# A change to a kernel

A Trainium2 kernel in Tile. Each change is traced through the code before it is run; then its result is given, and at the end why.

## The reference

~~~python
import jax, jax.numpy as jnp
from jax import lax
import numpy as np
D_MODEL = 2048
BATCH = 1
SEQ = 512
DEPTH = 1
GRID_W = 64
MIX_WIDTH = D_MODEL
CONV_WIDTH = MIX_WIDTH // 2
NA_HEADS = 16
NA_HEAD_DIM = (MIX_WIDTH - CONV_WIDTH) // NA_HEADS
NA_WIDTH = NA_HEADS * NA_HEAD_DIM
CONV_KERNEL = 31
WIN_ROWS_MAX = 8
WIN_COLS = 16
D_FF = 4 * D_MODEL
IN_COLS = 2 * CONV_WIDTH + 3 * NA_WIDTH
RMS_EPS = 1e-6
LN_EPS = 1e-5
NEG_INF = -1e30
kernel_name = "hybrid_conv_natten_encoder"
def rms_norm(x, g):
    xf = x.astype(jnp.float32)
    y = xf * lax.rsqrt(jnp.mean(xf * xf, axis=-1, keepdims=True) + RMS_EPS)
    return (y * g.astype(jnp.float32)).astype(x.dtype)
def layer_norm(x, g, b):
    xf = x.astype(jnp.float32)
    mu = jnp.mean(xf, axis=-1, keepdims=True)
    xc = xf - mu
    var = jnp.mean(xc * xc, axis=-1, keepdims=True)
    y = xc * lax.rsqrt(var + LN_EPS) * g.astype(jnp.float32) + b.astype(jnp.float32)
    return y.astype(x.dtype)
def conformer_conv_group(a, gate, w_dw, b_dw, ln_g, ln_b):
    u = a * jax.nn.sigmoid(gate)
    u = lax.conv_general_dilated(
        u, w_dw[:, None, :].astype(u.dtype),
        window_strides=(1,),
        padding=[(CONV_KERNEL // 2, CONV_KERNEL // 2)],
        dimension_numbers=("NWC", "WIO", "NWC"),
        feature_group_count=CONV_WIDTH,
    ) + b_dw.astype(u.dtype)
    return jax.nn.silu(layer_norm(u, ln_g, ln_b))
def neighbourhood_attention_group(q, k, v, rpb):
    B, T, _ = q.shape
    rows = T // GRID_W
    kr = min(WIN_ROWS_MAX, rows)
    r = np.arange(rows)
    c = np.arange(GRID_W)
    row_start = np.clip(r - kr // 2, 0, rows - kr)
    row_idx = row_start[:, None] + np.arange(kr)[None, :]
    col_start = np.clip(c - WIN_COLS // 2, 0, GRID_W - WIN_COLS)
    col_mask = (c[None, :] >= col_start[:, None]) & (c[None, :] < col_start[:, None] + WIN_COLS)
    dr = row_idx - r[:, None] + (WIN_ROWS_MAX - 1)
    dc = np.clip(c[None, :] - c[:, None], -(WIN_COLS - 1), WIN_COLS - 1) + (WIN_COLS - 1)
    bias = rpb[:, dr[:, None, :, None], dc[None, :, None, :]].astype(jnp.float32)
    def to_grid(t):
        return t.reshape(B, rows, GRID_W, NA_HEADS, NA_HEAD_DIM)
    qg, kg, vg = to_grid(q), to_grid(k), to_grid(v)
    k_rows = kg[:, row_idx]
    v_rows = vg[:, row_idx]
    s = jnp.einsum("brwhd,brkvhd->bhrwkv", qg, k_rows,
                   preferred_element_type=jnp.float32) * (NA_HEAD_DIM ** -0.5)
    s = jnp.where(col_mask[:, None, :], s + bias, NEG_INF)
    p = jax.nn.softmax(s.reshape(B, NA_HEADS, rows, GRID_W, kr * GRID_W), axis=-1)
    p = p.reshape(s.shape).astype(v.dtype)
    o = jnp.einsum("bhrwkv,brkvhd->brwhd", p, v_rows)
    return o.reshape(B, T, NA_WIDTH)
def setup_inputs(seed: int = 0) -> dict:
    key = jax.random.key(seed)
    ks = jax.random.split(key, 16)
    f32 = jnp.float32
    x = jax.random.normal(ks[0], (BATCH, SEQ, D_MODEL), f32)
    w_in = jax.random.normal(ks[1], (DEPTH, D_MODEL, IN_COLS), f32) * D_MODEL ** -0.5
    w_dw = jax.random.normal(ks[2], (DEPTH, CONV_KERNEL, CONV_WIDTH), f32) * CONV_KERNEL ** -0.5
    b_dw = jax.random.normal(ks[3], (DEPTH, CONV_WIDTH), f32) * 0.01
    conv_ln_g = 1.0 + 0.05 * jax.random.normal(ks[4], (DEPTH, CONV_WIDTH), f32)
    conv_ln_b = 0.01 * jax.random.normal(ks[5], (DEPTH, CONV_WIDTH), f32)
    rpb = 0.02 * jax.random.normal(ks[6], (DEPTH, NA_HEADS, 2 * WIN_ROWS_MAX - 1, 2 * WIN_COLS - 1), f32)
    w_out = jax.random.normal(ks[7], (DEPTH, MIX_WIDTH, D_MODEL), f32) * MIX_WIDTH ** -0.5
    w_up = jax.random.normal(ks[8], (DEPTH, D_MODEL, D_FF), f32) * D_MODEL ** -0.5
    w_down = jax.random.normal(ks[9], (DEPTH, D_FF, D_MODEL), f32) * D_FF ** -0.5
    pre_mix_g = 1.0 + 0.05 * jax.random.normal(ks[10], (DEPTH, D_MODEL), f32)
    post_mix_g = 1.0 + 0.05 * jax.random.normal(ks[11], (DEPTH, D_MODEL), f32)
    pre_mlp_g = 1.0 + 0.05 * jax.random.normal(ks[12], (DEPTH, D_MODEL), f32)
    post_mlp_g = 1.0 + 0.05 * jax.random.normal(ks[13], (DEPTH, D_MODEL), f32)
    return {"x": x, "w_in": w_in, "w_dw": w_dw, "b_dw": b_dw, "conv_ln_g": conv_ln_g,
            "conv_ln_b": conv_ln_b, "rpb": rpb, "w_out": w_out, "w_up": w_up, "w_down": w_down,
            "pre_mix_g": pre_mix_g, "post_mix_g": post_mix_g, "pre_mlp_g": pre_mlp_g,
            "post_mlp_g": post_mlp_g}
def reference(x, w_in, w_dw, b_dw, conv_ln_g, conv_ln_b, rpb, w_out, w_up, w_down,
              pre_mix_g, post_mix_g, pre_mlp_g, post_mlp_g):
    splits = [CONV_WIDTH, 2 * CONV_WIDTH, 2 * CONV_WIDTH + NA_WIDTH, 2 * CONV_WIDTH + 2 * NA_WIDTH]
    for l in range(DEPTH):
        h = rms_norm(x, pre_mix_g[l])
        proj = h @ w_in[l]
        a, gate, q, k, v = jnp.split(proj, splits, axis=-1)
        yc = conformer_conv_group(a, gate, w_dw[l], b_dw[l], conv_ln_g[l], conv_ln_b[l])
        ya = neighbourhood_attention_group(q, k, v, rpb[l])
        mix = jnp.concatenate([yc, ya], axis=-1) @ w_out[l]
        x = x + rms_norm(mix, post_mix_g[l])
        h = rms_norm(x, pre_mlp_g[l])
        f = jnp.square(jax.nn.relu(h @ w_up[l])) @ w_down[l]
        x = x + rms_norm(f, post_mlp_g[l])
    return x
_drawn_inputs = setup_inputs
def setup_inputs(seed=0):
    import zlib
    import numpy as np
    out = dict(_drawn_inputs(seed))
    spreads = {}
    factors = {'b_dw': 4.321, 'conv_ln_b': 7.182, 'rpb': 8.0}
    for name, (base, spread) in spreads.items():
        noise = np.random.default_rng([zlib.crc32(name.encode()), seed]).standard_normal(out[name].shape)
        drawn = base * np.exp(spread * noise) if base else spread * noise
        out[name] = __import__('jax').numpy.asarray(drawn.astype(out[name].dtype))
    for name, factor in factors.items():
        out[name] = (out[name] * factor).astype(out[name].dtype)
    return out
~~~

## The kernel

This version passes the check below. Parts that the changes do not touch are left out, as marked.

~~~python
from contextlib import ExitStack
import numpy as np
import concourse.bass as bass
import concourse.tile as tile
from concourse import mybir
from concourse._compat import with_exitstack
from concourse.masks import make_identity
F32 = mybir.dt.float32
F32R = mybir.dt.float32r
AF = mybir.ActivationFunctionType
ALU = mybir.AluOpType
AX = mybir.AxisListType
P = 128
T = 512
D = 2048
KT = D // P
F = 4 * D
CW = 1024
HEADS = 16
HD = 64
GW = 64
ROWS = T // GW
CK = 31
TAPPAD = CK // 2
WC = 16
RMS_EPS = 1e-6
LN_EPS = 1e-5
# ... lines 28 to 42 stand in the diff
    sb = ctx.enter_context(tc.tile_pool(name="sb", bufs=1))
    psp = ctx.enter_context(tc.tile_pool(name="ps", bufs=1, space=bass.MemoryType.PSUM))
    ctx.enter_context(tc.manual_schedule())
    Ah = sb.tile([P, KT, T], F32R, name="Ah")
    Al = sb.tile([P, KT, T], F32R, name="Al")
    M = sb.tile([P, 16, T], F32, name="M")
    S = sb.tile([P, 12, T], F32R, name="S")
    U = sb.tile([P, 2560], F32R, name="U")
    X = [sb.tile([P, D], F32, name=f"X{j}") for j in range(4)]
    G = sb.tile([P, D], F32, name="G")
    WR = [sb.tile([P, 1024], F32, name=f"WR{i}") for i in range(3)]
    WH = [sb.tile([P, 512], F32R, name=f"WH{i}") for i in range(4)]
    WL = [sb.tile([P, 512], F32R, name=f"WL{i}") for i in range(4)]
    PRM = sb.tile([P, PK], F32, name="PRM")
    ident = sb.tile([P, P], F32, name="ident")
    ones = sb.tile([P, 1], F32, name="ones")
    rb = sb.tile([P, T], F32, name="rb")
    junk = sb.tile([P, T], F32, name="junk")
    sm = sb.tile([P, 64], F32, name="sm")
    B = [psp.tile([P, 512], F32, name=f"B{i}") for i in range(8)]
    g1c = PRM[:, 0:16]
    g2c = PRM[:, 16:32]
    bdw = PRM[:, 32:40]
# ... lines 66 to 72 stand in the diff
    tmp = [X[0][:, 1344:1888], X[1][:, 1344:1888], X[3][:, 384:928], X[3][:, 928:1472]]
    up = [X[3][:, 1472:2016], G[:, 0:544], G[:, 544:1088], G[:, 1088:1632]]
    tl = [t[:, 0:T] for t in tmp]
    UH = [S[:, i, :] for i in range(8)]
    UL = [S[:, 8 + i, :] for i in range(4)] + [U[:, 512 * i:512 * i + 512] for i in range(4)]
    QH = [S[:, 0, :], S[:, 1, :]]
    QL = [S[:, 2, :], S[:, 3, :]]
    KH = [S[:, 4, :], S[:, 5, :]]
    KL = [S[:, 6, :], S[:, 7, :]]
    VH = [S[:, 8 + j // 2, 256 * (j % 2):256 * (j % 2) + 256] for j in range(4)]
    VL = [S[:, 10 + j // 2, 256 * (j % 2):256 * (j % 2) + 256] for j in range(4)]
    PTH = U[:, 0:1280]
    PTL = U[:, 1280:2560]
    f = lambda ap: ap.bitcast(F32)
    act = nc.scalar.activation
    V = nc.vector
    mm = nc.tensor.matmul
    clk = {"pe": 0.0, "dve": 0.0}
    def dv(c):
        clk["dve"] += c
# ... lines 93 to 132 stand in the diff
            if q["g"] is None:
                copy(h, raw)
                V.tensor_tensor(l, raw, f(h), ALU.subtract)
            else:
                copy(h, raw, q["g"])
                V.scalar_tensor_tensor(l, raw, q["g"], f(h), ALU.mult, ALU.subtract)
            dv(0.6 * q["w"] / 512)
            prepped[0] += 1
            if prepped[0] == len(pieces) or pieces[prepped[0]]["blk"] != q["blk"]:
                ensure_loaded(q["blk"] + 3)
    for kind, gi in SEQ:
# ... lines 144 to 158 stand in the diff
            k0 = 0
            if c == 0 and g == 0:
                steps.append(dict(kind="up0", c=c, g=g, k=3, p=fp, n=16, cost=10.4))
                k0 = 4
            for k in range(k0, 16):
                steps.append(dict(kind="up", c=c, g=g, k=k, p=fp + k, n=16, cost=2.6))
        for nb in range(4):
            last = c == NCH - 1 and nb == 3
            fp = add_pieces(8, 2, 512, res=([Ah[:, i, :] for i in range(8)], [Al[:, i, :] for i in range(8)]) if last else None)
            if last:
                for j in range(4):
                    steps.append(dict(kind="dseq", c=c, nb=nb, j=j, k=j, p=fp, n=4, cost=5.2))
            else:
                for k in range(8):
                    steps.append(dict(kind="down", c=c, nb=nb, k=k, p=fp + k, n=8, cost=2.6))
    nblk = blk
    assert tuple(wst.shape) == (nblk, P, 1024)
    vt = []
    t = 0.0
    for s in steps:
        vt.append(t)
        t += s["cost"] / 2.6
    vt.append(t)
    def at(v):
        i = 0
        while vt[i] < v - 1e-6:
            i += 1
        return i
    def first(kind, **kw):
        for i, s in enumerate(steps):
            if s["kind"] == kind and all(s[a] == b for a, b in kw.items()):
                return i
        raise KeyError(kind)
    bg_pe, bg = {}, {}
    def on_pe(v, fn):
        bg_pe.setdefault(at(v), []).append(fn)
    def on(v, fn):
        bg.setdefault(at(v), []).append(fn)
    def rstd(ss, n, scale, eps, col):
        v = sm[:, col + 4:col + 4 + n]
        s_ = sm[:, col + 8:col + 8 + n]
        r = sm[:, col:col + n]
        V.tensor_scalar(v, ss, scale, eps, ALU.mult, ALU.add)
        act(s_, v, AF.Sqrt)
        V.reciprocal(r, s_)
        V.tensor_tensor(s_, r, r, ALU.mult)
        V.tensor_tensor(s_, s_, v, ALU.mult)
        V.tensor_scalar(s_, s_, -0.5, 1.5, ALU.mult, ALU.add)
        V.tensor_tensor(r, r, s_, ALU.mult)
        dv(0.5)
        return r
    def bcast(r4, bank):
        for j in range(4):
            mm(B[bank][:, P * j:P * j + P], r4[:, j:j + 1].to_broadcast([P, P]), ident, start=True, stop=True)
    def colsum(src, bank):
        for j in range(4):
# ... lines 215 to 224 stand in the diff
        while a_done[0] <= min(k, KT - 1):
            i = a_done[0]
            copy(Ah[:, i, :], M[:, i, :], g1c[:, i:i + 1])
# ... lines 228 to 258 stand in the diff
    on(13, attn_setup)
    queue = []
    def grc(ap):
        return ap.rearrange("p (g r c) -> p g r c", g=8, r=8)
    def nat(ap):
        return ap.rearrange("p (r g c) -> p g r c", r=8, g=8)
    def evac_ag(gi):
        for i in range(4):
            V.tensor_tensor(tl[i], B[i], rb, ALU.mult)
            dv(0.6)
        for i in range(2):
            act(tl[2 + i], tl[2 + i], AF.Sigmoid)
        us = [up[2 * (gi % 2) + i] for i in range(2)]
        for i in range(2):
            nc.gpsimd.tensor_tensor(nat(us[i][:, TAPPAD:TAPPAD + T]), grc(tl[i]), grc(tl[2 + i]), ALU.mult)
        for d in range(CK):
            for i in range(2):
                j = 2 * gi + i
                src = us[i][:, d:d + T]
                if d == 0:
                    queue.append((0.35, lambda j=j, src=src: V.tensor_scalar(
                        M[:, j, :], src, wdw[:, j, 0:1], bdw[:, j:j + 1], ALU.mult, ALU.add)))
# ... lines 281 to 286 stand in the diff
        acc, sq = M[:, 14, :], M[:, 15, :]
        mub = up[0][:, 0:T]
# ... lines 289 to 298 stand in the diff
            else:
                t = rot[j % 3]
                act(t, M[:, j, :], AF.Square)
                nc.gpsimd.tensor_tensor(sq, sq, t, ALU.add)
        def center(j):
            V.tensor_tensor(M[:, j, :], M[:, j, :], mub, ALU.subtract)
            sqr(j)
        def fin(j):
# ... lines 307 to 327 stand in the diff
            dv(0.6)
        if gi < 3:
            split_qk()
    def split_qk():
        hs = QH + KH
        ls = QL + KL
        for i in range(4):
            copy(hs[i], tl[i])
            V.tensor_tensor(ls[i], tl[i], f(hs[i]), ALU.subtract)
# ... lines 337 to 350 stand in the diff
            V.scalar_tensor_tensor(VL[j], B[j][:, 0:256], r1[:, j:j + 1], f(VH[j]), ALU.mult, ALU.subtract)
            dv(0.4)
    def load_raw(h):
        nc.gpsimd.dma_start(RAW[h % 2], rawb[h])
    def make_comb(h):
        r = RAW[h % 2]
        win = bass.AP(tensor=r.tensor, offset=r.offset, ap=[list(r.ap[0]), [64, 3], [1, 256]])
        nc.gpsimd.tensor_tensor(comb.rearrange("p (a b) -> p a b", a=3), win,
                                mask.rearrange("p (a b) -> p a b", a=3), ALU.add)
    def windows(pp):
        return bass.AP(tensor=pp.tensor, offset=pp.offset + 64, ap=[list(pp.ap[0]), [320, 4], [1, 256]])
    def att_scores(h):
        hl = h % 4
        pr, o = hl // 2, 64 * (hl % 2)
        for half in range(2):
            bank = B[4 + half]
            for sl, b in enumerate(((1, 0), (3, 2))[half]):
                dst = bank[:, 256 * sl:256 * sl + 256]
                tq = slice(P * b, P * b + P)
                ks = slice(64 * START[b], 64 * START[b] + 256)
                qh, ql = QH[pr][o:o + 64, tq], QL[pr][o:o + 64, tq]
                kh, kl = KH[pr][o:o + 64, ks], KL[pr][o:o + 64, ks]
                mm(dst, qh, kh, start=True, stop=False, skip_group_check=True)
                mm(dst, qh, kl, start=False, stop=False, skip_group_check=True)
# ... lines 375 to 381 stand in the diff
                                   HD ** -0.5, comb[:, 256 * (1 - half):256 * (1 - half) + 512].rearrange("p (a b) -> p a b", a=2),
                                   ALU.mult, ALU.add)
# ... lines 384 to 401 stand in the diff
        clk["pe"] += 1.0
    def att_pt(h):
        for bank, o, n in ((6, 0, 512), (4, 512, 384), (5, 896, 384)):
            copy(PTH[:, o:o + n], B[bank][:, 0:n])
            V.tensor_tensor(PTL[:, o:o + n], B[bank][:, 0:n], f(PTH[:, o:o + n]), ALU.subtract)
        dv(1.6)
    def att_pv(h):
        pr = (h % 4) // 2
        vs = slice(P * pr, P * pr + P)
        lst = ((0, 0, 0, 256), (3, 256, 256, 256), (1, 512, 0, 384), (2, 896, 128, 384))
        first_ = True
        for kt, o, q0, n in lst:
            for a, b in ((VH, PTH), (VH, PTL), (VL, PTH)):
                mm(B[7][:, q0:q0 + n], a[kt][:, vs], b[:, o:o + n], start=first_,
                   stop=(kt == 2 and a is VL), skip_group_check=True)
                first_ = False
        clk["pe"] += 1.6
    def att_out(h):
        o = 64 * (h % 2)
        act(M[o:o + 64, 8 + h // 2, :], B[7][o:o + 64, :], AF.Copy)
# ... lines 422 to 433 stand in the diff
            on(max(v - 1, starts[h - 1] + 1 if h else 0), lambda h=h: make_comb(h))
            on_pe(v, lambda h=h: att_scores(h))
# ... lines 436 to 493 stand in the diff
    def oseq_post(j):
        act(junk, B[j], AF.Square, accum_out=ss[:, 4 * j + 3:4 * j + 4])
        V.tensor_tensor(M[:, 12 + j, :], B[j], G[:, 1536:2048], ALU.mult)
        if j in (1, 2):
            z_split(j - 1, (0, 1))
        r = tot_rstd(j, 20 if j % 2 else 32)
        add_scaled(j, r, (2, 3))
        for nb in (0, 1):
            xs = X[j][:, 512 * nb:512 * nb + 512]
            V.scalar_tensor_tensor(xs, M[:, 4 * nb + j, :], r, xs, ALU.mult, ALU.add)
        if j:
            z_split(j - 1, (2, 3) if j < 3 else range(4))
    def add_scaled(j, r, nbs):
        for nb in nbs:
            xs = X[j][:, 512 * nb:512 * nb + 512]
            copy(M[:, 4 * nb + j, :], M[:, 4 * nb + j, :], r)
            nc.gpsimd.tensor_tensor(xs, xs, M[:, 4 * nb + j, :], ALU.add)
    def z_transpose(j):
        for qd in range(4):
            for i in range(4):
                k = 4 * qd + i
                nc.tensor.transpose(B[4 + qd][:, P * i:P * i + P], X[j][:, P * k:P * k + P], ident)
        clk["pe"] += 1.6
    def z_split(j, qds):
        tk = slice(P * j, P * j + P)
        for qd in qds:
            src = B[4 + qd].rearrange("p (a b) -> p a b", a=4)
            hd = Ah[:, 4 * qd:4 * qd + 4, tk]
            copy(hd, src)
            V.tensor_tensor(Al[:, 4 * qd:4 * qd + 4, tk], src, f(hd), ALU.subtract)
    def x1_stat(j):
        act(M[:, j:16:4, :], X[j].rearrange("p (a b) -> p a b", a=4), AF.Square, accum_out=sm[:, j:j + 1])
    r2 = sm[:, 16:20]
    def r2_b():
        bcast(r2, 4)
        act(rb, B[4], AF.Copy)
    def evac_up(c, g):
        set_ = 4 * ((2 * c + g) % 2)
        for i in range(4):
            b = B[set_ + i]
            V.scalar_tensor_tensor(b, b, 0.0, rb, ALU.max, ALU.mult)
            act(b, b, AF.Square)
            copy(UH[4 * g + i], b)
            dv(0.6)
        for i in range(4):
            b = B[set_ + i]
            V.tensor_tensor(UL[4 * g + i], b, f(UH[4 * g + i]), ALU.subtract)
            dv(0.6)
    def evac_down(c, nb, set_):
        for j in range(4):
            m = M[:, 4 * nb + j, :]
            if c == 0:
                copy(m, B[set_ + j])
            else:
                V.tensor_tensor(m, B[set_ + j], m, ALU.add)
                dv(0.6)
            if c == NCH - 1:
                act(junk, m, AF.Square, accum_out=ss[:, 4 * j + nb:4 * j + nb + 1])
        if c == NCH - 1:
            for j in range(4):
                m = M[:, 4 * nb + j, :]
                nc.gpsimd.tensor_tensor(m, m, G[:, 512 * nb:512 * nb + 512], ALU.mult)
    def dseq_post(j, set_):
        m = M[:, 12 + j, :]
        V.tensor_tensor(m, B[set_ + j], m, ALU.add)
        act(junk, m, AF.Square, accum_out=ss[:, 4 * j + 3:4 * j + 4])
        mg = B[set_ + j] if j == 3 else m
        (V if j == 3 else nc.gpsimd).tensor_tensor(mg, m, G[:, 1536:2048], ALU.mult)
        r = tot_rstd(j, 20 if j % 2 else 32)
        off = 1 if j == 3 else 2
        add_scaled(j, r, range(off))
        for nb in range(off, 4):
            xs = X[j][:, 512 * nb:512 * nb + 512]
            V.scalar_tensor_tensor(xs, mg if nb == 3 else M[:, 4 * nb + j, :], r, xs, ALU.mult, ALU.add)
            if j == 3:
                nc.sync.dma_start(out[P * j:P * j + P, 512 * nb:512 * nb + 512], xs)
        if j == 3:
            nc.scalar.dma_start(out[P * j:P * j + P, 0:512], X[j][:, 0:512])
        else:
            nc.sync.dma_start(out[P * j:P * j + P], X[j])
    su = first("up0")
    bg.setdefault(su + 1, []).append(lambda: load_gains(gmlp))
    for j in range(4):
        bg.setdefault(su + 2 + j, []).append(lambda j=j: x1_stat(j))
    bg.setdefault(su + 7, []).append(lambda: rstd(sm[:, 0:4], 4, 1.0 / D, RMS_EPS, 16))
    bg_pe.setdefault(su + 9, []).append(r2_b)
    gap_until = 0.0
    set_ = 0
    for si, s in enumerate(steps):
        kind, p, k = s["kind"], s["p"], s["k"]
        lastk = k == s["n"] - 1
        if si == 0:
            for i in range(3):
                a_prep(i)
                ensure(i)
        elif kind == "ag" and s["gi"] == 0:
            a_prep(k + 2)
        if kind == "oseq" or kind == "dseq":
            ensure(p + 7 + (s["j"] + 1 if kind == "oseq" else 0))
# ... lines 593 to 602 stand in the diff
            fn()
        q = pieces[p]
        if k == 0 and kind == "down":
            set_ = 4 - set_
# ... lines 607 to 618 stand in the diff
                    z_transpose(3)
                    z_split(3, range(4))
                tk = slice(256 * half, 256 * half + 256)
                for kk in range(4):
                    qq = pieces[p + kk]
                    for n in range(4):
                        hh, ll = qq["h"][:, P * n:P * n + P], qq["l"][:, P * n:P * n + P]
                        mm(acc[n][:, tk], hh, Ah[:, kk, tk], start=(kk == 0 and half == 0), stop=False, skip_group_check=True)
                        mm(acc[n][:, tk], hh, Al[:, kk, tk], start=False, stop=False, skip_group_check=True)
                        mm(acc[n][:, tk], ll, Ah[:, kk, tk], start=False, stop=False, skip_group_check=True)
        elif kind == "v":
            for j in range(4):
                tk = slice(P * j, P * j + P)
                dst = acc[j][:, 0:256]
                mm(dst, Ah[:, k, tk], q["h"], start=(k == 0), stop=False)
                mm(dst, Al[:, k, tk], q["h"], start=False, stop=False)
# ... lines 635 to 653 stand in the diff
                set_ = 4 - set_
                acc = B[set_:set_ + 4]
            tk = slice(P * j, P * j + P)
            for kk in range(8):
                qq = pieces[p + kk]
                if kind == "oseq":
                    ah, al = Ah[:, 8 + kk, tk], Al[:, 8 + kk, tk]
                else:
                    ah, al = UH[kk][:, tk], UL[kk][:, tk]
                mm(acc[j], ah, qq["h"], start=(kk == 0 and kind == "dseq"), stop=False, skip_group_check=True)
                mm(acc[j], al, qq["h"], start=False, stop=False, skip_group_check=True)
                mm(acc[j], ah, qq["l"], start=False, stop=(kk == 7), skip_group_check=True)
# ... lines 666 to 670 left out
                dseq_post(j, set_)
        clk["pe"] += s["cost"]
        for fn in bg.get(si, ()):
            fn()
        while queue:
            it = queue[0]
            if it[0] == "gap":
                if gap_until == 0.0:
                    gap_until = si + it[1]
                if si < gap_until:
                    break
# ... lines 682 to 688 stand in the diff
            it[1]()
        if lastk:
            if kind == "ag":
                evac_ag(s["gi"])
            elif kind == "qk":
                evac_qk(s["gi"])
# ... lines 695 to 702 stand in the diff
                evac_down(s["c"], s["nb"], set_)
def _layout(inputs):
    f = {k: np.asarray(v) for k, v in inputs.items()}
    r, g, c = np.meshgrid(np.arange(8), np.arange(8), np.arange(8), indexing="ij")
    perm = (r * GW + g * 8 + c).transpose(1, 0, 2).reshape(-1)
    x = f["x"].reshape(T, D)
    xp = np.ascontiguousarray(x[perm])
    xT = np.ascontiguousarray(xp.T.reshape(8, 2, P, T).transpose(0, 2, 1, 3).reshape(8, P, 1024))
    def blocks(w, per):
        k, n = w.shape
        return w.reshape(k // (P * per), per, P, n).transpose(0, 2, 1, 3).reshape(-1, P, 1024)
    wi, wo, wu, wd = f["w_in"][0], f["w_out"][0], f["w_up"][0], f["w_down"][0]
    parts = []
    for kind, gi in SEQ:
        s = lambda o: wi[:, o + 256 * gi:o + 256 * gi + 256]
        if kind == "ag":
            parts.append(blocks(np.concatenate([s(0), s(1024)], 1), 2))
        elif kind == "qk":
# ... lines 721 to 728 stand in the diff
            parts.append(blocks(wu[:, o:o + 512], 2))
        for nb in range(4):
            parts.append(blocks(wd[FC * ch:FC * ch + FC, 512 * nb:512 * nb + 512], 2))
    wst = np.concatenate(parts, 0)
    cols = lambda v: v.reshape(-1, P).T
    pk = np.concatenate([cols(f["pre_mix_g"][0]), cols(f["pre_mlp_g"][0]), cols(f["b_dw"][0]),
                         cols(f["conv_ln_g"][0]), cols(f["conv_ln_b"][0]),
                         f["w_dw"][0].reshape(CK, 8, P).transpose(2, 1, 0).reshape(P, 8 * CK)], 1)
    rp = np.pad(f["rpb"][0], ((0, 0), (0, 0), (16, 16)))
    g2, rq, c8 = [a.reshape(-1) for a in np.meshgrid(np.arange(2), np.arange(8), np.arange(8), indexing="ij")]
    cq = g2 * 8 + c8
    jg, rk, ck = np.meshgrid(np.arange(6), np.arange(8), np.arange(8), indexing="ij")
    ri = rk.reshape(-1)[None, :] - rq[:, None] + 7
    ci = (jg * 8 + ck).reshape(-1)[None, :] - cq[:, None] + 15
    rawb = np.ascontiguousarray(rp[:, ri, ci])
    kg, _, kc = [a.reshape(-1) for a in np.meshgrid(np.arange(4), np.arange(8), np.arange(8), indexing="ij")]
    mask = np.zeros((P, 3, 256), np.float32)
    for v, b in ((0, 3), (1, 1), (2, 0)):
        cc = 16 * b + cq
        cs = np.clip(cc - WC // 2, 0, GW - WC)
        ckey = 8 * START[b] + kg * 8 + kc
        ok = (ckey[None, :] >= cs[:, None]) & (ckey[None, :] < cs[:, None] + WC)
        mask[:, v, :] = np.where(ok, 0.0, NEG)
    return perm, [("xT", xT), ("xp", xp), ("wst", wst), ("pk", np.ascontiguousarray(pk)),
                  ("gmix", f["post_mix_g"][0]), ("gmlp", f["post_mlp_g"][0]), ("rawb", rawb),
                  ("mask", mask.reshape(P, 768))]
def kernel(**inputs):
# ... lines 756 to 760 left out
    for name, a in arrs:
        a = np.ascontiguousarray(a)
        arrays[f"in_{name}_dram"] = a
        args.append(nc.dram_tensor(f"in_{name}_dram", a.shape, mybir.dt.from_np(a.dtype), kind="ExternalInput").ap())
    args.append(nc.dram_tensor("out_0_dram", (T, D), F32, kind="ExternalOutput").ap())
# ... lines 766 to 768 left out
    got = np.asarray(r.results[0]["out_0_dram"])
    y = np.empty_like(got)
    y[perm] = got
    return y.reshape(1, T, D)
~~~

## The check

Each version is built for the chip and then run in the instruction-level simulator with its race detector on. The run must end, and the outputs must be finite and agree with the reference within bounds. A version can fail by a data race, a semaphore race, a deadlock, NaN or inf, wrong values, a read of memory that it has not written, or a refusal by the build. The simulator fills memory that was never written with NaN and refuses most reads of bytes that still belong to an earlier tile. Tile gives a tile its slot at its first write; tiles of one tag take their slots in the order in which the code first writes them, while other ready work may be reordered; a deadlock over slots is found when the kernel is built. The race detector takes semaphore waits and drains, with what follows from them, as order. Queue order serves between TensorE's matmuls and transposes, except in the row-tile case below; on another engine it does not order a compute instruction's write after an earlier compute instruction's read, whatever the distance. It also counts as data races, when nothing orders them, two engines on one PSUM bank and 32-partition quadrant, reads included; two matmuls from different row tiles of one tiling mode into one bank and quadrant; and two Pool instructions in which different Q7 cores both read or both write the same 16 partitions, the cores being counted from each operand's start partition. A wait on an engine's compute instruction covers its earlier compute instructions. Most reads of SBUF or PSUM bytes last written under another tensor's name are refused, padding included.

## Change 1, to the kernel above

~~~diff
--- before.py
+++ after.py
@@ -28,15 +28,23 @@
 NEG = -1e30
 NCH = 8
 FC = F // NCH
-LEAD = 3
-TAP = 0.72
+TAP = 0.78
+TR = 5
+PV = 3
+OFF = 0.5
+PERIOD = (7.0, 6.0, 8.0, 8.0)
+LNC = 0.66
+SLACK = 0.6
+MARG = 2.5
 START = (0, 1, 3, 4)
 PBASE = (384, 0, 1024, 704)
 PW = 1344
 PK = 16 + 16 + 8 + 8 + 8 + 8 * CK
 SEQ = (("ag", 0), ("ag", 1), ("qk", 0), ("v", 0), ("ag", 2), ("qk", 1), ("v", 1), ("ag", 3),
        ("qk", 2), ("v", 2), ("qk", 3), ("v", 3))
-OUT = ((0, 0), (1, 0), (2, 0), (2, 1), (0, 1), (1, 1), (3, 0), (3, 1))
+YA, YC = tuple(range(8)), tuple(range(8, 16))
+OUT = ((0, YA[:4] + YC, "part"), (1, YA[:6] + YC, "part"), (2, YA[:6] + YC + YA[6:], "full"),
+       (0, YA[4:], "rest"), (1, YA[6:], "rest"), (3, YA, "open"), (3, YC, "seq"))
 @with_exitstack
 def encoder_layer(ctx, tc, xT, xp, wst, pk, gmix, gmlp, rawb, maskc, out):
     nc = tc.nc
@@ -66,7 +74,8 @@
     lng = PRM[:, 40:48]
     lnb = PRM[:, 48:56]
     wdw = PRM[:, 56:56 + 8 * CK].rearrange("p (j d) -> p j d", d=CK)
-    PP = [X[0][:, 0:PW], X[1][:, 0:PW]]
+    pp = X[0][:, 0:PW]
+    vraw = X[1][:, 0:1024]
     comb = X[2][:, 0:768]
     mask = X[2][:, 768:1536]
     RAW = [X[2][:, 1536:1920], X[3][:, 0:384]]
@@ -93,40 +102,46 @@
     def copy(o, i, scale=1.0):
         act(o, i, AF.Copy, scale=scale)
     pieces = []
+    ring = [0]
     blk = 0
     steps = []
     def add_pieces(n, per, width, gain=None, res=None):
         nonlocal blk
         first = len(pieces)
         for i in range(n):
-            pieces.append(dict(blk=blk + i // per, off=(i % per) * width, w=width,
+            a = b = ring[0]
+            if res is None:
+                if width == 512:
+                    a = (a + 1) // 2 * 2
+                ring[0] = b = a + width // 256
+            pieces.append(dict(blk=blk + i // per, off=(i % per) * width, w=width, a=a, b=b,
                                g=None if gain is None else g2c[:, i:i + 1],
                                res=None if res is None else (res[0][i], res[1][i])))
         blk += n // per
         return first
     loaded = [0]
     prepped = [0]
-    last_slot = [0]
     def load_block(b):
         t = WR[b % 3]
-        if b == 0:
-            nc.sync.dma_start(t[:, 0:512], wst[b][:, 0:512])
-            nc.sync.dma_start(t[:, 512:1024], wst[b][:, 512:1024])
-        else:
+        if b:
             nc.sync.dma_start(t, wst[b])
     def ensure_loaded(b):
         while loaded[0] <= min(b, nblk - 1):
             load_block(loaded[0])
             loaded[0] += 1
+    def ahead(p):
+        t = p
+        while t + 1 < len(pieces) and pieces[t + 1]["res"] is None and pieces[t + 1]["b"] - pieces[p]["a"] <= 8:
+            t += 1
+        return t
     def ensure(p):
         while prepped[0] <= min(p, len(pieces) - 1):
             q = pieces[prepped[0]]
             ensure_loaded(q["blk"])
             raw = WR[q["blk"] % 3][:, q["off"]:q["off"] + q["w"]]
             if q["res"] is None:
-                i = last_slot[0] % 4
-                last_slot[0] += 1
-                h, l = WH[i][:, :q["w"]], WL[i][:, :q["w"]]
+                i, o = q["a"] // 2 % 4, q["a"] % 2 * 256
+                h, l = WH[i][:, o:o + q["w"]], WL[i][:, o:o + q["w"]]
             else:
                 h, l = q["res"]
             q["h"], q["l"] = h, l
@@ -144,15 +159,14 @@
         fp = add_pieces(16, 4 if kind == "v" else 2, 256 if kind == "v" else 512)
         for k in range(16):
             steps.append(dict(kind=kind, gi=gi, k=k, p=fp + k, n=16, cost=1.3 if kind == "v" else 2.6))
-    for nb, half in OUT:
-        last = (nb, half) == (3, 1)
-        fp = add_pieces(8, 2, 512, res=(UH, UL) if last else None)
-        if last:
+    for gi, (nb, ks, mode) in enumerate(OUT):
+        fp = add_pieces(len(ks), 2, 512, res=(UH, UL) if mode == "seq" else None)
+        if mode == "seq":
             for j in range(4):
                 steps.append(dict(kind="oseq", j=j, p=fp, n=4, k=j, cost=5.2))
         else:
-            for k in range(8):
-                steps.append(dict(kind="out", nb=nb, half=half, k=k, p=fp + k, n=8, cost=2.6))
+            for i, kk in enumerate(ks):
+                steps.append(dict(kind="out", nb=nb, mode=mode, gi=gi, kk=kk, k=i, p=fp + i, n=len(ks), cost=2.6))
     for c in range(NCH):
         for g in range(2):
             fp = add_pieces(16, 2, 512, gain=True)
@@ -215,10 +229,7 @@
             mm(B[bank][:, j:j + 1], src[:, P * j:P * j + P], ones, start=True, stop=True)
     xt_loaded = [0]
     def load_xT(b):
-        if b == 0:
-            for i in range(2):
-                nc.scalar.dma_start(M[:, i, :], xT[0][:, 512 * i:512 * i + 512])
-        else:
+        if b:
             nc.scalar.dma_start(M[:, 2 * b:2 * b + 2, :], xT[b].rearrange("p (k t) -> p k t", k=2))
     a_done = [0]
     def a_prep(k):
@@ -228,31 +239,39 @@
             V.scalar_tensor_tensor(Al[:, i, :], M[:, i, :], g1c[:, i:i + 1], f(Ah[:, i, :]), ALU.mult, ALU.subtract)
             dv(0.66)
             a_done[0] += 1
-    nc.scalar.dma_start(PRM[:, 0:32], pk[:, 0:32])
-    load_xT(0)
-    ensure_loaded(0)
-    nc.gpsimd.memset(ones, 1.0)
+    nc.vector.memset(ones, 1.0)
+    nc.vector.memset(f(WH[3]), 0.0)
+    nc.gpsimd.dma_start(PRM[:, 0:32], pk[:, 0:32])
+    nc.sync.dma_start(M[:, 0, :], xT[0][:, 0:512])
+    nc.scalar.dma_start(WR[0][:, 0:512], wst[0][:, 0:512])
+    nc.sync.dma_start(M[:, 1, :], xT[0][:, 512:1024])
+    nc.sync.dma_start(WR[0][:, 512:1024], wst[0][:, 512:1024])
     copy(sm[:, 63:64], ones)
+    for i in range(7):
+        mm(B[7], WH[3][:, 0:P], WH[3], start=True, stop=True)
     load_xT(1)
     nc.scalar.dma_start(PRM[:, 32:], pk[:, 32:])
     for b in range(2, 8):
         on(b - 2, lambda b=b: load_xT(b))
-    for j in range(4):
-        on(4 + j, lambda j=j: nc.scalar.dma_start(X[j], xp[P * j:P * j + P]))
     make_identity(nc, ident)
-    def x_stat(j):
-        act(X[j], X[j], AF.Square, accum_out=sm[:, j:j + 1])
+    def x_stat(k):
+        a = tl[3]
+        if k == 0:
+            act(a, M[:, 0, :], AF.Square)
+        else:
+            act(tl[k % 3], M[:, k, :], AF.Square)
+            nc.gpsimd.tensor_tensor(a, a, tl[k % 3], ALU.add)
     r1 = sm[:, 16:20]
-    for j in range(4):
-        on(8 + 1.2 * j, lambda j=j: x_stat(j))
+    for k in range(16):
+        on(max(0, k - 3), lambda k=k: x_stat(k))
+    on_pe(14, lambda: colsum(tl[3], 7))
     def r1_b():
         bcast(r1, 4)
         act(rb, B[4], AF.Copy)
-    on(12.5, lambda: rstd(sm[:, 0:4], 4, 1.0 / D, RMS_EPS, 16))
-    on_pe(14, r1_b)
+    on(14, lambda: rstd(B[7][:, 0:4], 4, 1.0 / D, RMS_EPS, 16))
+    on_pe(15, r1_b)
     def attn_setup():
-        nc.gpsimd.memset(PP[0], 0.0)
-        nc.gpsimd.memset(PP[1], 0.0)
+        nc.gpsimd.memset(pp, 0.0)
         for u in up:
             nc.gpsimd.memset(u, 0.0)
         nc.gpsimd.dma_start(mask, maskc)
@@ -281,6 +300,12 @@
                 else:
                     queue.append((TAP, lambda j=j, src=src, d=d: V.scalar_tensor_tensor(
                         M[:, j, :], src, wdw[:, j, d:d + 1], M[:, j, :], ALU.mult, ALU.add)))
+        acc = M[:, 14, :]
+        for i in range(2):
+            j = 2 * gi + i
+            a = M[:, 0, :] if j == 1 else acc
+            if j:
+                queue.append((0.0, lambda a=a, j=j: nc.gpsimd.tensor_tensor(acc, a, M[:, j, :], ALU.add)))
         if gi == 3:
             layer_norm()
     def layer_norm():
@@ -289,10 +314,6 @@
         rot = [up[1][:, 0:T], up[2][:, 0:T], up[3][:, 0:T]]
         mean = sm[:, 32:36]
         q = queue.append
-        def sums():
-            nc.gpsimd.tensor_tensor(acc, M[:, 0, :], M[:, 1, :], ALU.add)
-            for j in range(2, 8):
-                nc.gpsimd.tensor_tensor(acc, acc, M[:, j, :], ALU.add)
         def sqr(j):
             if j == 0:
                 act(sq, M[:, 0, :], AF.Square)
@@ -307,21 +328,20 @@
             t = rot[j % 3]
             V.tensor_tensor(t, M[:, j, :], mub, ALU.mult)
             act(grc(M[:, j, :]), nat(t), AF.Silu, bias=lnb[:, j:j + 1], scale=lng[:, j:j + 1])
-        q((0.0, sums))
-        q(("gap", 5))
+        q(("gap", 2))
         q((0.1, lambda: (colsum(acc, 7), V.tensor_scalar(mean, B[7][:, 0:4], 1.0 / CW, None, ALU.mult))))
         q(("gap", 1))
         q((0.0, lambda: (bcast(mean, 7), copy(mub, B[7]))))
         q(("gap", 1))
         for j in range(8):
-            q((0.66, lambda j=j: center(j)))
+            q((LNC, lambda j=j: center(j)))
         q(("gap", 4))
         q((0.5, lambda: (colsum(sq, 7), rstd(B[7][:, 0:4], 4, 1.0 / CW, LN_EPS, 36))))
         q(("gap", 1))
         q((0.0, lambda: (bcast(sm[:, 36:40], 7), copy(mub, B[7]))))
         q(("gap", 1))
         for j in range(8):
-            q((0.66, lambda j=j: fin(j)))
+            q((LNC, lambda j=j: fin(j)))
     def evac_qk(gi):
         for i in range(4):
             V.tensor_tensor(tl[i], B[i], rb, ALU.mult)
@@ -337,14 +357,14 @@
             dv(0.66)
     def split_v():
         for j in range(4):
-            src = M[:, 14 + j // 2, 256 * (j % 2):256 * (j % 2) + 256]
+            src = vraw[:, 256 * j:256 * j + 256]
             copy(VH[j], src)
             V.tensor_tensor(VL[j], src, f(VH[j]), ALU.subtract)
             dv(0.35)
     def evac_v(gi):
         if gi == 3:
             for j in range(4):
-                copy(M[:, 14 + j // 2, 256 * (j % 2):256 * (j % 2) + 256], B[j][:, 0:256], r1[:, j:j + 1])
+                copy(vraw[:, 256 * j:256 * j + 256], B[j][:, 0:256], r1[:, j:j + 1])
             return
         for j in range(4):
             copy(VH[j], B[j][:, 0:256], r1[:, j:j + 1])
@@ -375,7 +395,6 @@
                 mm(dst, ql, kh, start=False, stop=True, skip_group_check=True)
         clk["pe"] += 1.3
     def att_soft1(h):
-        pp = PP[h % 2]
         w = windows(pp)
         for half in range(2):
             V.scalar_tensor_tensor(w[:, 2 * half:2 * half + 2, :], B[4 + half].rearrange("p (a b) -> p a b", a=2),
@@ -384,18 +403,17 @@
         V.tensor_reduce(sm[:, 48:52], w, AX.X, ALU.max, negate=True)
         dv(2.5)
     def att_exp(h):
-        w = windows(PP[h % 2])
+        w = windows(pp)
         for i in range(4):
             act(w[:, i, :], w[:, i, :], AF.Exp, bias=sm[:, 48 + i:49 + i], accum_out=sm[:, 52 + i:53 + i])
     def att_norm(h):
-        w = windows(PP[h % 2])
+        w = windows(pp)
         V.reciprocal(sm[:, 56:60], sm[:, 52:56])
         dv(0.1)
         for i in range(4):
             copy(w[:, i, :], w[:, i, :], sm[:, 56 + i:57 + i])
     TRB = (((0, 6), 0), ((0, 6), 0))
     def att_transpose(h):
-        pp = PP[h % 2]
         for bank, cols in ((6, (384, 0, 1088 + 128, 704 + 128)), (4, (512, 128, 960)), (5, (256, 1088, 704))):
             for i, c in enumerate(cols):
                 nc.tensor.transpose(B[bank][:, P * i:P * i + P], pp[:, c:c + P], ident)
@@ -422,12 +440,17 @@
     def plan_attention():
         starts = {}
         e = [vt[first("v", gi=g, k=15)] + 0.5 for g in range(4)]
-        period = (7.0, 8.0, 6.0, 6.0)
+        period = PERIOD
         for h in range(HEADS):
             g = h // 4
-            starts[h] = e[g] + 1.0 + period[g] * (h % 4)
+            starts[h] = e[g] + OFF + period[g] * (h % 4)
+            if h:
+                starts[h] = max(starts[h], starts[h - 1] + TR + 1)
         on(starts[11] + 0.5, split_qk)
-        on(starts[11] + 7.5, split_v)
+        on(starts[11] + TR + PV + 0.5, split_v)
+        late = vt[first("out", gi=0, k=0)]
+        assert starts[9] + TR + PV < late + 13 and starts[11] + TR + PV < late + 14
+        assert starts[13] + TR + PV < late + 36 and starts[15] + TR + PV < late + 37
         for h in range(HEADS):
             v = starts[h]
             on(v - 4, lambda h=h: load_raw(h))
@@ -436,58 +459,59 @@
             on(v + 1, lambda h=h: att_soft1(h))
             on(v + 2, lambda h=h: att_exp(h))
             on(v + 3, lambda h=h: att_norm(h))
-            on_pe(v + 5, lambda h=h: att_transpose(h))
-            on(v + 5, lambda h=h: att_pt(h))
-            on_pe(v + 7, lambda h=h: att_pv(h))
-            on(v + 7, lambda h=h: att_out(h))
+            tr = TR
+            on_pe(v + tr, lambda h=h: att_transpose(h))
+            on(v + tr, lambda h=h: att_pt(h))
+            on_pe(v + tr + PV, lambda h=h: att_pv(h))
+            on(v + tr + PV, lambda h=h: att_out(h))
     plan_attention()
-    mix_done = [0]
-    def mix_prep(k):
-        while mix_done[0] <= k:
-            i = mix_done[0]
-            copy(Ah[:, i, :], M[:, i, :])
-            V.tensor_tensor(Al[:, i, :], M[:, i, :], f(Ah[:, i, :]), ALU.subtract)
-            dv(0.66)
-            mix_done[0] += 1
+    def mix_prep(kk):
+        src = M[:, (kk + 8) % 16, :]
+        copy(Ah[:, kk, :], src)
+        V.tensor_tensor(Al[:, kk, :], src, f(Ah[:, kk, :]), ALU.subtract)
+        dv(0.6)
     def flush():
         while queue:
             it = queue.pop(0)
             if it[0] != "gap":
                 dv(it[0])
                 it[1]()
-    s0 = first("out", nb=0, half=0, k=0)
+    s0 = first("out", gi=0, k=0)
+    for k in range(4):
+        bg.setdefault(s0 + k - 7, []).append(lambda k=k: mix_prep(k))
     for k in range(8):
-        bg.setdefault(s0 + k - 4 if k else s0 - 4, []).append(lambda k=k: (flush(), mix_prep(k)))
-    s1 = first("out", nb=2, half=1, k=0)
-    for k in range(8):
-        bg.setdefault(s1 + k - 3, []).append(lambda k=k: mix_prep(8 + k))
+        bg.setdefault(s0 + 1 + k, []).append(lambda k=k: (flush(), mix_prep(8 + k)))
+    for k in (4, 5):
+        bg.setdefault(s0 + 9 + k, []).append(lambda k=k: mix_prep(k))
+    for k in (6, 7):
+        bg.setdefault(s0 + 30 + k, []).append(lambda k=k: mix_prep(k))
     def load_gains(src):
         nc.gpsimd.dma_start(G, bass.AP(tensor=src.tensor, offset=src.offset, ap=[[0, P], [1, D]]))
     def load_x():
         for j in range(4):
             nc.gpsimd.dma_start(X[j], xp[P * j:P * j + P])
-    bg.setdefault(s1 - 6, []).append(lambda: load_gains(gmix))
-    bg.setdefault(s1 + 8, []).append(load_x)
+    bg.setdefault(s0 + 14, []).append(lambda: load_gains(gmix))
+    bg.setdefault(s0 + 38, []).append(load_x)
     ss = sm[:, 0:16]
-    def evac_out(nb, half):
+    def evac_out(nb, mode, bank):
         gb = G[:, 512 * nb:512 * nb + 512]
         for j in range(4):
             m = M[:, 4 * nb + j, :]
-            if half == 0 and nb < 2:
-                copy(m, B[j])
-            elif nb < 2:
-                V.tensor_tensor(m, B[j], m, ALU.add)
-                act(junk, m, AF.Square, accum_out=ss[:, 4 * j + nb:4 * j + nb + 1])
-                dv(0.6)
-            elif half == 1:
-                act(junk, B[j], AF.Square, accum_out=ss[:, 4 * j + nb:4 * j + nb + 1])
-                V.tensor_tensor(m, B[j], gb, ALU.mult)
-                dv(0.6)
-        if half == 1 and nb < 2:
+            b = bank[j]
+            if mode == "part":
+                copy(m, b)
+                continue
+            if mode == "rest":
+                V.tensor_tensor(m, b, m, ALU.add)
+                b = m
+            act(junk, b, AF.Square, accum_out=ss[:, 4 * j + nb:4 * j + nb + 1])
+            if mode == "full":
+                V.tensor_tensor(m, b, gb, ALU.mult)
+            dv(0.6)
+        if mode == "rest":
             for j in range(4):
                 m = M[:, 4 * nb + j, :]
-                V.tensor_tensor(m, m, gb, ALU.mult)
-                dv(0.66)
+                nc.gpsimd.tensor_tensor(m, m, gb, ALU.mult)
     def tot_rstd(j, col):
         V.tensor_reduce(sm[:, 60 + j:61 + j], ss[:, 4 * j:4 * j + 4], AX.X, ALU.add)
         return rstd(sm[:, 60 + j:61 + j], 1, 1.0 / D, RMS_EPS, col)
@@ -593,10 +617,9 @@
         elif kind == "up0":
             ensure(p + 3)
         else:
-            extra = 0
-            if (kind == "out" and (s["nb"], s["half"]) == (3, 0)) or (kind == "down" and s["c"] == NCH - 1 and s["nb"] == 2):
-                extra = max(0, k - 4) * 2
-            ensure(p + LEAD + extra)
+            ensure(ahead(p))
+            if (kind == "out" and s["mode"] == "open") or (kind == "down" and s["c"] == NCH - 1 and s["nb"] == 2):
+                ensure(p + 3 + max(0, k - 4) * 2)
         start_pe = max(clk["pe"], 0)
         clk["dve"] = max(clk["dve"], start_pe - 0.6)
         for fn in bg_pe.get(si, ()):
@@ -607,12 +630,14 @@
         if kind == "up" or kind == "up0":
             set_ = 4 * ((2 * s["c"] + s["g"]) % 2)
         acc = B[set_:set_ + 4] if kind in ("up", "up0", "down", "dseq") else B[0:4]
+        if kind == "out" and (s["nb"], s["mode"]) == (1, "rest"):
+            acc = B[4:8]
         if kind in ("ag", "qk", "up"):
-            for n in range(4):
-                hh, ll = q["h"][:, P * n:P * n + P], q["l"][:, P * n:P * n + P]
-                mm(acc[n], hh, Ah[:, k, :], start=(k == 0), stop=False, skip_group_check=True)
-                mm(acc[n], hh, Al[:, k, :], start=False, stop=False, skip_group_check=True)
-                mm(acc[n], ll, Ah[:, k, :], start=False, stop=lastk, skip_group_check=True)
+            order = [(n, t) for t in range(3) for n in range(4)] if si == 0 else [(n, t) for n in range(4) for t in range(3)]
+            for n, t in order:
+                w = q["l" if t == 2 else "h"][:, P * n:P * n + P]
+                mm(acc[n], w, (Al if t == 1 else Ah)[:, k, :], start=(k == 0 and t == 0), stop=(lastk and t == 2),
+                   skip_group_check=True)
         elif kind == "up0":
             for half in range(2):
                 if half == 1:
@@ -635,19 +660,15 @@
                 mm(dst, Ah[:, k, tk], q["l"], start=False, stop=lastk)
         elif kind in ("out", "down"):
             if kind == "out":
-                kk = k + 8 * s["half"]
-                keep = s["nb"] >= 2
-                ah, al = Ah[:, kk, :], Al[:, kk, :]
-                st = k == 0 and not (keep and s["half"] == 1)
-                en = lastk and not (keep and s["half"] == 0)
+                ah, al = Ah[:, s["kk"], :], Al[:, s["kk"], :]
             else:
                 ah, al = UH[k], UL[k]
-                st, en = k == 0, lastk
+            st, en = k == 0, lastk and s.get("mode") != "open"
             for j in range(4):
                 tk = slice(P * j, P * j + P)
                 mm(acc[j], ah[:, tk], q["h"], start=st, stop=False, skip_group_check=True)
-                mm(acc[j], al[:, tk], q["h"], start=False, stop=False, skip_group_check=True)
-                mm(acc[j], ah[:, tk], q["l"], start=False, stop=en, skip_group_check=True)
+                mm(acc[j], ah[:, tk], q["l"], start=False, stop=False, skip_group_check=True)
+                mm(acc[j], al[:, tk], q["h"], start=False, stop=en, skip_group_check=True)
         elif kind in ("oseq", "dseq"):
             j = s["j"]
             if kind == "dseq" and j == 0:
@@ -682,7 +703,7 @@
                 gap_until = 0.0
                 queue.pop(0)
                 continue
-            if clk["dve"] + it[0] > clk["pe"] - (1.9 if lastk else 0.0):
+            if clk["dve"] + it[0] > clk["pe"] - (MARG if lastk else SLACK):
                 break
             queue.pop(0)
             dv(it[0])
@@ -695,8 +716,8 @@
             elif kind == "v":
                 evac_v(s["gi"])
             elif kind == "out":
-                if not (s["nb"] >= 2 and s["half"] == 0):
-                    evac_out(s["nb"], s["half"])
+                if s["mode"] != "open":
+                    evac_out(s["nb"], s["mode"], acc)
             elif kind == "up":
                 evac_up(s["c"], s["g"])
             elif kind == "down":
@@ -721,8 +742,9 @@
             parts.append(blocks(np.concatenate([s(2048), s(3072)], 1), 2))
         else:
             parts.append(blocks(s(4096), 4))
-    for nb, half in OUT:
-        parts.append(blocks(wo[1024 * half:1024 * half + 1024, 512 * nb:512 * nb + 512], 2))
+    for nb, ks, _ in OUT:
+        rows = np.concatenate([np.arange(P) + P * ((k + 8) % 16) for k in ks])
+        parts.append(blocks(wo[rows, 512 * nb:512 * nb + 512], 2))
     for ch in range(NCH):
         for g_ in range(2):
             o = FC * ch + 512 * g_
~~~

### Trace

1. The diff in order.
 - Constants: `TAP`, `TR`, `PV`, `PERIOD` and others. `OUT` becomes seven groups with modes.
 - Views: one `pp` in X[0][:, 0:1344], and `vraw` in X[1][:, 0:1024].
 - WH/WL become a ring of eight 256-column halves, with `ahead(p)` as lookahead.
 - Startup: manual loads of M[:,0], M[:,1] and WR[0], a memset of WH[3], and seven warm matmuls into B[7].
 - `x_stat` squares M chunks into tl and sums in tl[3]; `colsum` goes into B[7].
 - LN sums are taken incrementally in M[:,14].
 - Attention timing, `mix_prep` order, `evac_out` modes and B[4:8] for (1,"rest").
 - Matmul order and the host weight rows.

2. Ring. A 512 piece takes two aligned halves, a 256 piece one. `ahead(p)` admits piece t only while `pieces[t]["b"] - pieces[p]["a"] <= 8`. First trip p=0: a=0 and piece 3 has b=8, so slots 0..3 are filled. In a v group, a rises by 1 and eight pieces fit. Sixteen v pieces keep the ring even. Could a slot be refilled before its matmul is emitted? Everything from p to t lies in one window of eight halves, so no live piece is overwritten. Around `open`, k=7 asks for fp+16, the first up piece, whose slot follows fp+7's. That is fp+4's slot, already consumed. `oseq` j=3 reaches four up pieces, after all open pieces. up0 then uses exactly those four.

3. Blocks. `load_block(0)` now issues nothing, but the two manual DMAs fill WR[0] halves 0:512 and 512:1024. `ensure(1)` finishes block 0 and calls `ensure_loaded(3)`, so block 3 reuses WR[0] after both preps. OUT counts are 12+14+16+4+2+8+8=64 pieces, or 32 blocks, and each count is even. The former 8×8 also gives 32, so the `nblk` assert holds.

4. Startup operands. The memset writes WH[3] through `f(...)` before the matmuls read it, so the bytes are written under that tile. Output is 128×512 fp32, one bank. Piece 3's prep later rewrites WH[3], and Tile orders that against the matmuls. Does the build object to F32R operands whose bytes came through an F32 view? The Trainium skill does not say; zero is exact in either form, and this stays a small open risk. B[7] is restarted by `start=True` in colsum.

5. RMS statistic. x_stat(k) sits at step max(0,k-3). k=4 at step 1 needs block 2, loaded at step 0; k=15 at step 12 needs block 7, loaded at step 5. The colsum is at step 14 on the PE side, `rstd` is in step 14's bg, and `r1_b` runs at step 15 before its matmuls. evac_ag(0) ends step 15, so rb exists. The sum runs over 16×128=2048 features with scale 1/D. attn_setup at 13 clears pp, X[3][:,1472:2016] and G parts, none of them tl.

6. Virtual times: v0 ends at 56, v1 at 96, v2 at 136, v3 at 160 = late.
 - Heads 0..3 start at 56.5, 63.5, 70.5, 77.5.
 - Heads 4..7 start at 96.5 to 114.5 by 6.
 - Heads 8..11 start at 136.5, 144.5, 152.5, 160.5.
 - Heads 12..15, by the max with previous+6, start at 166.5, 172.5, 178.5, 184.5.
 
 The asserts read 152.5<173, 168.5<174, 180.5<196 and 192.5<197, and all hold.

7. Is a single `pp` enough? Transpose is at start+5, and the next `att_soft1` is at least start+7. Exp and norm, at start+2 and start+3, lie before the transpose. The zero pads are outside the windows and stay zero. comb(h) is formed at v-1, at least previous+5, after soft1 at previous+1. B[4]/B[5] are evacuated at +5 and the next scores come at +6. These close.

8. Q/K/V reuse. Head 3's scores at 77.5 precede the qk1 split at 87, and its PV at 85.5 precedes v1. split_qk at 161 falls after head 11's scores, which are on the PE list of that step. split_v at 169 falls after head 11's PV, also on the PE list. Head 12 scores at 167 and multiplies V at 175. tl[0..3] from evac_qk(3) at 151 see no writer before 161. vraw is written in v3's last step and read at 169; load_x comes only at s0+38.

9. LN. For j=1 `acc` = M0+M1, then each j is added after its taps, all eight once. `flush` at s0+1 forces the rest. Could its B[7] colsum strike between head 10's PV and att_out, both mapped to 161? att_pv is on the PE list and att_out enters bg during plan_attention, before the flush entry is appended, so att_out comes first. Head 12's write to M14 at 175 follows the flush.

10. Tap sources. evac_ag(gi+2) overwrites `up`. The 62 gi=0 taps amount to about 47.5 µs of modelled work, against 56 steps×2.6=146 µs before evac_ag(2). For gi=1 the window is similarly wide, to step 112. The old sources are therefore consumed first.

11. mix_prep. kk 0..3 at s0-7..s0-4 write Ah[0..3] after v3 k=9..12, when those chunks are spent. Heads 0..7 ended at 122.5. kk 8..15 are made at s0+1..8 and used at s0+4..11. kk 4,5 at s0+13,14 are used from s0+16. kk 6,7 at s0+36,37 are used at s0+40,41. Evacuations into M[0..3] at s0+11, M[4..7] at s0+25 and M[8..11] at s0+41 all follow the prep of their sources. Weight rows `(k + 8) % 16` match `M[:, (kk + 8) % 16, :]`; oseq uses Ah[8+kk] with YC.

12. Output sums. Group 0 takes kk 0-3,8-15 and later 4-7; group 1 takes 0-5,8-15 and later 6,7; group 2 takes all. Each has 16 chunks. "rest" adds B to M, squares, then multiplies by the gain on Pool from SBUF. G arrives at s0+14. ss gets nb 0,1,2 and, in oseq_post, 3. (1,"rest") uses B[4:8] at s0+46,47, after attention's end. "open" starts B[0:4] and leaves it unstopped; the oseq matmuls continue with start=False. In the reordered products the start is on the first and the stop on the last. Step 0's t-outer order starts each of the four banks at t=0.

13. Forecast: no fault was found. The riskiest new access is LN's B[7] use beside head 10's output, closed by the order in which `bg` is filled. Next is the zeroed WH[3] read as F32R, legal by every printed line. A pass is expected.

Verdict before the run: it passes the check (chance of passing: 80 in 100).

### Result

The version passed the check.

## Why change 1 passed

A near version gave wrong values:

~~~text
output 0 (1, 512, 2048): relative error 3.863e-01 (under 2e-2 is asked for); farthest at (0, 291, 1391): 0.2777096629142761 for 3.584472179412842
~~~

From that version to this one:

~~~diff
--- before.py
+++ after.py
@@ -44,6 +44,6 @@
        ("qk", 2), ("v", 2), ("qk", 3), ("v", 3))
 YA, YC = tuple(range(8)), tuple(range(8, 16))
-OUT = ((0, YA[:6] + YC, "part"), (1, YA[:6] + YC, "part"), (2, YA[:6] + YC + YA[6:], "full"),
-       (0, YA[6:], "rest"), (1, YA[6:], "rest"), (3, YA, "open"), (3, YC, "seq"))
+OUT = ((0, YA[:4] + YC, "part"), (1, YA[:6] + YC, "part"), (2, YA[:6] + YC + YA[6:], "full"),
+       (0, YA[4:], "rest"), (1, YA[6:], "rest"), (3, YA, "open"), (3, YC, "seq"))
 @with_exitstack
 def encoder_layer(ctx, tc, xT, xp, wst, pk, gmix, gmlp, rawb, maskc, out):
@@ -450,5 +450,6 @@
         on(starts[11] + TR + PV + 0.5, split_v)
         late = vt[first("out", gi=0, k=0)]
-        assert starts[13] + TR + PV < late + 34 and starts[15] + TR + PV < late + 35
+        assert starts[9] + TR + PV < late + 13 and starts[11] + TR + PV < late + 14
+        assert starts[13] + TR + PV < late + 36 and starts[15] + TR + PV < late + 37
         for h in range(HEADS):
             v = starts[h]
@@ -477,10 +478,12 @@
                 it[1]()
     s0 = first("out", gi=0, k=0)
-    for k in range(6):
+    for k in range(4):
         bg.setdefault(s0 + k - 7, []).append(lambda k=k: mix_prep(k))
     for k in range(8):
-        bg.setdefault(s0 + 3 + k, []).append(lambda k=k: (flush(), mix_prep(8 + k)))
-    for k in range(6, 8):
-        bg.setdefault(s0 + 28 + k, []).append(lambda k=k: mix_prep(k))
+        bg.setdefault(s0 + 1 + k, []).append(lambda k=k: (flush(), mix_prep(8 + k)))
+    for k in (4, 5):
+        bg.setdefault(s0 + 9 + k, []).append(lambda k=k: mix_prep(k))
+    for k in (6, 7):
+        bg.setdefault(s0 + 30 + k, []).append(lambda k=k: mix_prep(k))
     def load_gains(src):
         nc.gpsimd.dma_start(G, bass.AP(tensor=src.tensor, offset=src.offset, ap=[[0, P], [1, D]]))
@@ -489,5 +492,5 @@
             nc.gpsimd.dma_start(X[j], xp[P * j:P * j + P])
     bg.setdefault(s0 + 14, []).append(lambda: load_gains(gmix))
-    bg.setdefault(s0 + 36, []).append(load_x)
+    bg.setdefault(s0 + 38, []).append(load_x)
     ss = sm[:, 0:16]
     def evac_out(nb, mode, bank):
~~~

The easiest break is the hand-off from attention to `mix_prep`. `mix_prep(5)` copies `M[:, 13, :]`, which heads 10 and 11 fill through `att_out`. Head 11 starts at 160.5, so with `TR + PV` = 8 its output is due at 168.5. `at` rounds that up to the step at 169, which is s0+9.

Here `for k in (4, 5)` places the preps at s0+13 and s0+14. Group 0 takes only `YA[:4]`, so chunks 4 and 5 are first multiplied at s0+16 and s0+17. The new assert `starts[11] + TR + PV < late + 14` guards this: 168.5 < 174.

The near version ran `for k in range(6)` at `s0 + k - 7`, which puts `mix_prep(5)` at s0-2, virtual time 159. Head 10 writes at s0+1 and head 11 at s0+9, both later. The prep therefore took the finite leftover of `M[:, 13, :]`, by the printed lines the `xT` chunk loaded there. Every output column got a wrong chunk. `mix_prep(4)` at 158.5 was safe, since head 9 is due at 152.5.

Tile keeps conflicting accesses in the order in which the code writes them, so the early read was ordered before the late write. That gives no race, only wrong values. The deciding rule comes from the code's own schedule. The message gives the relative error of 3.863e-01 and does not name the chunk; the chunk is found by recount.

The trace in hindsight. Step 6 holds the deciding number, 168.5 < 174. Step 11 places the preps and uses correctly, but ties only heads 0..7 to their prep and never says which heads feed chunks 4 to 7, so the real hazard is closed only through the asserts.

Step 10 is false at "56 steps×2.6=146 µs". From `evac_ag(0)` to `evac_ag(2)` lie 64 steps, 16 of them at cost 1.3, for 145.6 in all; the window holds. Its "to step 112" is virtual time 112, the end of step 127.

Step 13's choice of B[7] as riskiest is not what the near run shows; that hazard is closed as step 9 says. The result settles step 4's doubt about the zeroed `WH[3]` for build and simulator. Chip: not run.

To carry over. When a hand-placed schedule moves a copy of a buffer, compute the latest producer's step for each chunk and compare it with the copy's step, because an early read in program order is ordered and, where the bytes hold finite leftovers written under the same tile, shows only as wrong values.
